# A change to a kernel

A Trainium2 kernel in Tile for eight cores. Each change is traced through the code before it is run; then its result is given, and at the end why.

## The inputs

From the reference program:

~~~python
D_MODEL = 2048
BATCH = 1
SEQ = 256
DEPTH = 1
N_META = 16
MIX_WIDTH = D_MODEL
POOL_WIDTH = MIX_WIDTH // 2
CONV_WIDTH = MIX_WIDTH - POOL_WIDTH
POOL_WINDOWS = (2, 4, 8, 16)
N_POOL_GROUPS = len(POOL_WINDOWS)
POOL_GROUP_DIM = POOL_WIDTH // N_POOL_GROUPS
CONV_HEADS = 8
CONV_KSIZE = 31
IN_WIDTH = POOL_WIDTH + 2 * CONV_WIDTH
PEER_HEADS = 8
PEER_NKEYS = 128
PEER_EXPERTS = PEER_NKEYS * PEER_NKEYS
PEER_QDIM = 256
PEER_HALF = PEER_QDIM // 2
PEER_TOPK = 16
PEER_ROWS = 16
RMS_EPS = 1e-6
LN_EPS = 1e-5
kernel_name = "hymba_pool_conformer_peer_block"
_drawn_inputs = setup_float32
def setup_float32(seed: int = 0) -> dict:
    key = jax.random.key(0)
    ks = jax.random.split(key, 20)
    f32 = jnp.float32
    D, L = D_MODEL, DEPTH
    def nrm(k, shape, scale):
        return jax.random.normal(k, shape, f32) * scale
    return {
        "x": nrm(ks[0], (BATCH, SEQ, D), 1.0),
        "meta_tokens": nrm(ks[1], (N_META, D), 1.0),
        "mix_norm_g": 1.0 + nrm(ks[2], (L, D), 0.02),
        "w_in": nrm(ks[3], (L, D, IN_WIDTH), D ** -0.5),
        "pool_w": nrm(ks[4], (L, N_POOL_GROUPS, POOL_GROUP_DIM, POOL_GROUP_DIM), POOL_GROUP_DIM ** -0.5),
        "pool_scale": 1.0 + nrm(ks[5], (L, POOL_WIDTH), 0.02),
        "conv_dw_w": nrm(ks[6], (L, CONV_KSIZE, CONV_WIDTH), CONV_KSIZE ** -0.5),
        "conv_dw_b": nrm(ks[7], (L, CONV_WIDTH), 0.02),
        "conv_ln_g": 1.0 + nrm(ks[8], (L, CONV_WIDTH), 0.02),
        "conv_ln_b": nrm(ks[9], (L, CONV_WIDTH), 0.02),
        "conv_pw_w": nrm(ks[10], (L, CONV_WIDTH, CONV_WIDTH), CONV_WIDTH ** -0.5),
        "conv_pw_b": nrm(ks[11], (L, CONV_WIDTH), 0.02),
        "w_out": nrm(ks[12], (L, MIX_WIDTH, D), MIX_WIDTH ** -0.5),
        "ffn_norm_g": 1.0 + nrm(ks[13], (L, D), 0.02),
        "peer_wq": nrm(ks[14], (L, D, PEER_HEADS * PEER_QDIM), D ** -0.5),
        "peer_keys": nrm(ks[15], (L, PEER_HEADS, 2, PEER_NKEYS, PEER_HALF), PEER_HALF ** -0.5),
        "peer_down": nrm(ks[16], (L, PEER_EXPERTS, D), D ** -0.5),
        "peer_up": nrm(ks[17], (L, PEER_EXPERTS, D), 0.5),
        "final_norm_g": 1.0 + nrm(ks[18], (D,), 0.02),
    }
def setup_float32(seed=0):
    import zlib
    import numpy as np
    out = dict(_drawn_inputs(seed))
    spreads = {}
    factors = {}
    for name, (base, spread) in spreads.items():
        noise = np.random.default_rng([zlib.crc32(name.encode()), seed]).standard_normal(out[name].shape)
        drawn = base * np.exp(spread * noise) if base else spread * noise
        out[name] = __import__('jax').numpy.asarray(drawn.astype(out[name].dtype))
    for name, factor in factors.items():
        out[name] = (out[name] * factor).astype(out[name].dtype)
    return out
def setup_inputs():
    return {k: jnp.asarray(v).astype(jnp.bfloat16) for k, v in setup_float32(0).items()}
~~~

## The kernel

This version passes the check below. Parts that the changes do not touch are left out, as marked.

~~~python
from contextlib import ExitStack
from concourse import mybir
import concourse.bass as bass
BF = mybir.dt.bfloat16
F32 = mybir.dt.float32
U32 = mybir.dt.uint32
ALU = mybir.AluOpType
AF = mybir.ActivationFunctionType
AX = mybir.AxisListType
X8 = ("core_a", "core_b", "hbm")
RG = [list(range(8))]
P = 128
D = 2048
T = 256
NM = 16
TT = T + NM
RMS_EPS = 1e-6
LN_EPS = 1e-5
NEG = -3.0e38
DEPTH = 3
BY_PE = (0, 1, 2, 3, 4, 5, 8, 9, 14)
RING = 6
def input_shard_spec():
    return {
        "conv_dw_w": (None, None, X8),
        "conv_dw_b": (None, X8),
        "pool_scale": (None, X8),
        "conv_pw_w": (None, None, X8),
        "conv_pw_b": (None, X8),
        "w_out": (None, None, X8),
        "ffn_norm_g": (None, X8),
        "final_norm_g": (X8,),
        "peer_wq": (None, None, X8),
        "peer_keys": (None, X8, None, None, None),
        "peer_down": (None, X8, None),
        "peer_up": (None, X8, None),
    }
def kernel(tc, ins, outs):
    nc = tc.nc
    out = outs[0]
    pid = nc.partition_id()
    grp = pid // 2
    half = pid % 2
    SYNC = mybir.DependencyInfo(mybir.DependencyClass.Sync, mybir.DependencyReason.DATA)
    chain = []
    class Ordered:
        def __init__(self, eng):
            self.eng = eng
        def __getattr__(self, op):
            f = getattr(self.eng, op)
            def call(*args, **kw):
                return tc.keep_in_program_order(f(*args, **kw))
            return call
    pe, dve, act_, pool, sp = (Ordered(e) for e in (nc.tensor, nc.vector, nc.scalar, nc.gpsimd, nc.sync))
    act_.preload_act_table(AF.Silu)
    def load(dst, src, paced=True, after=None):
        i = sp.dma_start(out=dst, in_=src)
        if after is not None:
            tc.add_manual_dep(i.ins, after.ins.name, SYNC, reason="leave the queues to an exchange")
        if paced:
            if len(chain) >= DEPTH:
                tc.add_manual_dep(i.ins, chain[-DEPTH].ins.name, SYNC, reason="pace loads")
            chain.append(i)
        return i
    with tc.sbuf_pool(name="persist", bufs=1) as pp:
        def T1(shape, dt, name):
            return pp.tile(shape, dt, name=name)
        f1 = [T1([P, 8, 130], F32, f"f1_{a}") for a in range(2)]
        b1 = [T1([P, 8, 256], BF, f"b1_{a}") for a in range(2)]
        f3 = [T1([P, 8, 130], F32, f"f3_{a}") for a in range(2)]
        bk = [T1([P, 3, P], BF, f"bk_{a}") for a in range(2)]
        p1 = [T1([P, 130], F32, f"p1_{a}") for a in range(2)]
        p3 = p1
        p2 = [T1([P, 256], BF, f"p2_{a}") for a in range(2)]
        pk = [T1([48, P], BF, f"pk_{a}") for a in range(2)]
        V16 = lambda t: t[:].bitcast(BF)
        dT = T1([P, 8, 2048], F32, "dT")
        dTv = dT[:].rearrange("p k e -> p (k e)").bitcast(BF).rearrange("p (k e two) -> p k e two", k=8, two=2)
        gel = [T1([P, 2048], BF, f"gel{a}") for a in range(2)]
        act = [T1([P, 16, P], BF, f"act{a}") for a in range(2)]
        wq = T1([P, 16, 256], BF, "wq")
        keysT = T1([P, 2, P], F32, "keysT")
        h2t = T1([P, 2, 256], F32, "h2t")
        gfin = T1([P, 256], BF, "gfin")
        rs3 = T1([P, 2], F32, "rs3")
        rsb = [T1([P, P], F32, f"rsb{a}") for a in range(2)]
        ident = T1([P, P], BF, "ident")
        identf = T1([P, P], F32, "identf")
        onesf = T1([P, P], F32, "onesf")
        onesb = T1([P, 1], BF, "onesb")
        iota = T1([P, P], BF, "iota")
        mhalf = T1([P, 4], F32, "mhalf")
        pool.memset(mhalf[:], -0.5)
        def rsqrt(ap, n):
            pool.tensor_tensor(ap, ap, mhalf[:, 0:n], ALU.pow)
        with tc.collective(replica_groups=RG, sems=16,
                           shared_outs=[t[:] for t in f1 + b1 + f3 + bk]) as cc, ExitStack() as ctx:
            sems = list(cc.sems)
            sent = {}
            def gather(dst, src, k, whole=None, form="R p f -> S p R f", sizes=None):
                n = sent[k][1] if k in sent else 0
                n += cc.remote_dma_broadcast_einops(dst, src, remote_sem=sems[k], repeat=form, sizes=sizes)
                sent[k] = whole if whole is not None else [dst], n
            def deal(dst, src, k):
                gather(dst, src, k, form="R (j c) f -> S (R j) c f", sizes={"c": 8, "j": 16})
            def scatter(dst, src, k):
                sent[k] = [dst], cc.remote_dma_broadcast_einops(dst, src, remote_sem=sems[k],
                                                              rearrange="R p S f -> S p R f")
            def arrive(k):
                dst, n = sent[k]
                cc.wait_inc(sems[k], n, acquire=dst)
            tail = ctx.enter_context(ExitStack())
            ptp = tail.enter_context(tc.psum_pool(name="ptp", bufs=2))
            with tc.psum_pool(name="pfl", bufs=2) as pfl, tc.psum_pool(name="pmm", bufs=4) as pmm:
                ring = []
                wqsrc = ins["peer_wq"][0].rearrange("(p k) x -> p k x", k=16)
                dnt = pp.tile([P, RING, 512], F32, name="dnt")
                evac = [0]
                late_loads = []
                first = []
                def slot(n):
                    return first[0][:, n % RING, :] if n < RING or 2 * RING <= n < 3 * RING else dnt[:, n % RING, :]
                def before(n):
                    return n - 2 * RING if n < 4 * RING else n - RING
                def last_read(n):
                    return n | 1 if n // 2 in BY_PE else n
                held = [True]
                evacuated = [None]
                def next_piece(after=None):
                    n = len(ring)
                    if n == 32:
                        return
                    if n // 2 in BY_PE:
                        i, b = n // 2, n % 2
                        load(slot(n).bitcast(BF), ins["peer_down"][0, i * P:(i + 1) * P, b * 1024:(b + 1) * 1024],
                             after=after)
                        ring.append(n)
                        return
                    src = ins["peer_down"][0, n * 64:(n + 1) * 64, :].rearrange("(g e) (q f) -> q e g f", g=2, q=4)
                    dst = slot(n).bitcast(BF).rearrange("p (g f) -> p g f", g=2)
                    for g in range(2):
                        load(dst[:, g], src[:, :, g], g == 1, after=after if g == 0 else None)
                    ring.append(n)
                def fill(cnt, engines="DA", defer=False):
                    todo = []
                    for _ in range(cnt):
                        n = evac[0]
                        if n == 32:
                            break
                        evac[0] += 1
                        src = dst = None
                        if n // 2 in BY_PE:
                            i, b = n // 2, n % 2
                            t = pfl.tile([P, 512], F32, name="tf")[:] if n % 2 else TP()[:].bitcast(F32)
                            both = first[0] if n < RING or 2 * RING <= n < 3 * RING else dnt
                            pairs = both[:, 2 * i % RING:2 * i % RING + 2, :].rearrange("p s f -> p (s f)")
                            pairs = pairs.rearrange("p (r c) -> p c r", c=8)
                            for k in range(4):
                                pe.transpose(t[:, k * P:(k + 1) * P], pairs[:, b * 4 + k], identf[:])
                            src = t.rearrange("p (k e) -> p k e", k=4)
                            dst = dT[:, b * 4:(b + 1) * 4, i * P:(i + 1) * P]
                        todo.append((n, src, dst, engines[n % len(engines)]))
                        if not defer:
                            drain(todo)
                    return todo
                def drain(todo):
                    while todo:
                        n, src, dst, eng = todo.pop(0)
                        if src is not None:
                            mark = act_.copy(dst, src) if eng == "A" else dve.tensor_copy(dst, src)
                        for g in range(2 if src is None else 0):
                            src = slot(n)[:, g * 256:(g + 1) * 256].rearrange("p (h j c) -> p c h j", h=2, c=8)
                            e = n * 64 + g * 32
                            mark = dve.transpose(out=dT[:, :, e:e + 32].rearrange("p c (h j) -> p c h j", h=2), in_=src)
                        while not held[0] and len(ring) < 32 and last_read(before(len(ring))) <= n:
                            next_piece()
                        if late_loads:
                            late_loads[0](2 if len(ring) < 32 else 4)
                        evacuated[0] = mark
                def MM():
                    return pmm.tile([P, 512], F32, name="mm")
                def TP():
                    return ptp.tile([P, 1024], BF, name="tp")
                hg = lambda a, k: V16(f3[a])[:, k // 2, (k % 2) * P:(k % 2 + 1) * P]
                def scores_q(a):
                    arrive(4 + a)
                    st3 = MM()
                    pe.matmul(st3[:, 0:1], f1[a][0:8, 0, 0:P], onesf[0:8, 0:1], start=True, stop=True)
                    dve.tensor_scalar(rs3[:, a:a + 1], st3[:, 0:1], 1.0 / D, RMS_EPS, ALU.mult, ALU.add)
                    rsqrt(rs3[:, a:a + 1], 1)
                    qT = pp.tile([P, 2, P], F32, name="qT")
                    pq = MM()
                    for q in range(2):
                        for k in range(16):
                            pe.matmul(pq[:, q * P:(q + 1) * P], wq[:, k, q * P:(q + 1) * P], hg(a, k),
                                             start=(k == 0), stop=(k == 15))
                    act_.copy(qT[:], pq[:, 0:256].rearrange("p (a b) -> p a b", a=2))
                    return qT
                def scores_s(a, qT):
                    s = pp.tile([P, 2, P], F32, name="s")
                    ps = MM()
                    for q in range(2):
                        pe.matmul(ps[:, q * P:(q + 1) * P], qT[:, q, :], keysT[:, q, :], start=True, stop=True)
                    act_.activation(s[:], ps[:, 0:256].rearrange("p (q n) -> p q n", q=2), AF.Copy,
                                         scale=rs3[:, a:a + 1])
                    return s
                def top16(vals, idx, src, tmp):
                    dve.max(out=vals[:, 0:8], in_=src)
                    dve.match_replace(tmp, vals[:, 0:8], src, NEG)
                    dve.max(out=vals[:, 8:16], in_=tmp)
                    dve.max_index(idx[:, 0:8], vals[:, 0:8], src)
                    dve.max_index(idx[:, 8:16], vals[:, 8:16], tmp)
# ... lines 213 to 215 left out
                work = T1([P, 256], F32, "work")
                def lists(a, s):
                    s2 = work[:].rearrange("p (q n) -> p q n", q=2)
                    for q in range(2):
                        top16(v[a][:, q], vi[a][:, q], s[:, q], s2[:, q])
# ... lines 221 to 223 left out
                def route_top(a):
                    cand = pp.tile([P, 256], F32, name="cand")
                    cand2 = work
                    dve.tensor_tensor(cand[:].rearrange("p (i j) -> p i j", i=16),
                                      v[a][:, 0, :].unsqueeze(2).to_broadcast([P, 16, 16]),
                                      v[a][:, 1, :].unsqueeze(1).to_broadcast([P, 16, 16]), ALU.add)
                    top16(tv[a][:], pos[a][:], cand[:], cand2[:])
                    nm = T1([P, 1], F32, f"nm{a}")
                    dve.tensor_scalar(nm[:], tv[a][:, 0:1], -0.5, None, ALU.mult)
                    return nm
# ... lines 234 to 257 left out
                def send_routes(a, t=None):
                    t = TP() if t is None else t
                    pe.transpose(t[0:48, 0:P], pack[a][:].rearrange("p v k -> p (v k)"), ident[:])
                    dve.tensor_copy(pk[a][:], t[0:48, 0:P])
                    n = 0
                    for w in range(3):
                        n += cc.remote_dma_broadcast_einops(bk[a][:, w, :], pk[a][w * 16:(w + 1) * 16, :],
                                                            remote_sem=sems[6 + a], repeat="R k t -> S (R k) t")
                    sent[6 + a] = [bk[a][:]], n
                GSs = wq[:].rearrange("p (a s h) t -> p a s (h t)", a=2, s=8)
                def gates_mine(a):
                    arrive(6 + a)
                    mine = T1([P, 3, 16], F32, f"mine{a}")
                    dve.tensor_copy(mine[:], bk[a][:, :, bass.ds(pid * 16, 16)])
                    return mine
                def gates_build(a, mine, t4):
                    A = pp.tile([P, 4, P], BF, name="A")
                    B = pp.tile([P, 4, P], BF, name="B")
                    for u in range(4):
                        tt = t4 * 4 + u
                        dve.tensor_scalar(A[:, u, :], iota[:], mine[:, 0, tt:tt + 1], mine[:, 2, tt:tt + 1],
                                          ALU.is_equal, ALU.mult)
                        (dve if u < 2 else pool).tensor_scalar(B[:, u, :], iota[:], mine[:, 1, tt:tt + 1], None,
                                                              ALU.is_equal)
                    return a, t4, A, B
                def gates(built, psum=MM):
                    a, t4, A, B = built
                    GSv = GSs[:, a].rearrange("p s (i t) -> p s i t", t=16)
                    pg = psum()
                    for u in range(4):
                        pe.matmul(pg[:, u * P:(u + 1) * P], B[:, u, :], A[:, u, :], start=True, stop=True)
                    act_.copy(GSv[:, :, :, t4 * 4:(t4 + 1) * 4].rearrange("p s i u -> p u s i"),
                              pg[:].rearrange("p (u s i) -> p u s i", u=4, s=8))
                def send_gates(a):
                    scatter(V16(f1[a])[:, :, 0:256], GSs[:, a], 8 + a)
                def hidden(a, j, ph=None):
                    us = (2, 3) if ph is not None else (0, 1)
                    ph = MM() if ph is None else ph
                    for u in us:
                        i = j * 4 + u
                        for k in range(16):
                            pe.matmul(ph[:, u * P:(u + 1) * P], dTv[:, k // 2, i * P:(i + 1) * P, k % 2], hg(a, k),
                                      start=(k == 0), stop=(k == 15))
                    return ph
                def gelu(a, j, ph):
                    pv = ph[:].rearrange("p (i t) -> p i t", i=4)
                    dve.tensor_tensor(pv, pv, rsb[a][:].unsqueeze(1).to_broadcast([P, 4, P]), ALU.mult)
                    act_.activation(gel[a][:, j * 512:(j + 1) * 512], ph[:], AF.Gelu)
                def spread_rs(a):
                    dgr = pp.tile([P, P], F32, name="dgr")
                    dve.tensor_scalar(dgr[:], identf[:], rs3[:, a:a + 1], None, ALU.mult)
                    pb = MM()
                    pe.matmul(pb[:, 0:P], onesf[:], dgr[:], start=True, stop=True)
                    act_.copy(rsb[a][:], pb[:, 0:P])
                def gated(a, h):
                    if h == 0:
                        arrive(8 + a)
                    G = V16(f1[a])[:, :, 0:256].rearrange("p r (i t) -> p i r t", t=16)
                    s = slice(h * 4, h * 4 + 4)
                    dve.tensor_tensor(
                        act[a][:, s].rearrange("p i (r t) -> p i r t", t=16),
                        gel[a][:, h * 512:(h + 1) * 512].rearrange("p (i r t) -> p i r t", i=4, t=16),
                        G[:, s], ALU.mult)
                with tc.sbuf_pool(name="early", bufs=1) as ep:
                    def E1(shape, dt, name):
                        return ep.tile(shape, dt, name=name)
                    junk = E1([P, 256], BF, "junk")
                    dve.memset(junk[:], 0.0)
                    def warm(n):
                        t = MM()
                        for _ in range(n):
                            pe.matmul(t[:, 0:256], junk[:, 0:P], junk[:], start=True, stop=True)
                    warm(15)
                    spare = lambda k: dT[:, k, 1024:2048].bitcast(BF)
# ... lines 332 to 350 left out
                    def small_loads():
                        for r0, n, ap in ((0, 8, ins["conv_ln_g"][0]), (8, 8, ins["conv_ln_b"][0]),
                                          (16, 1, ins["pool_scale"][0]), (17, 1, ins["conv_pw_b"][0]),
                                          (18, 2, ins["ffn_norm_g"][0].rearrange("(p two) -> two p", two=2))):
                            pool.dma_start(out=vr2[r0:r0 + n, :], in_=rows(ap, n))
                        pool.dma_start(out=gfin[:], in_=ins["final_norm_g"][:].unsqueeze(0).to_broadcast([P, 256]))
# ... lines 357 to 367 left out
                    pool.memset(onesf[:], 1.0)
                    pool.affine_select(out=identf[:], in_=onesf[:], compare_op=ALU.is_equal, fill=0.0, base=0,
                                            pattern=[[-1, P]], channel_multiplier=1)
                    pool.tensor_copy(ident[:], identf[:])
                    pool.memset(onesb[:], 1.0)
                    pool.iota(iota[:], pattern=[[1, P]], base=0, channel_multiplier=0,
                                   allow_small_or_imprecise_dtypes=True)
                    sel8 = E1([P, NM], F32, "sel8")
                    pool.memset(sel8[:], 1.0)
                    pool.affine_select(out=sel8[:], in_=sel8[:], compare_op=ALU.is_ge, fill=0.0, base=0,
                                            pattern=[[-8, NM]], channel_multiplier=1)
                    pool.affine_select(out=sel8[:], in_=sel8[:], compare_op=ALU.is_ge, fill=0.0, base=7,
                                            pattern=[[8, NM]], channel_multiplier=-1)
                    inv = E1([P, 4], F32, "inv")
# ... lines 382 to 388 left out
                    V = lambda c: vcol[:, c:c + 1]
# ... lines 390 to 396 left out
                    def stats(a):
                        if a == 0:
                            act_.activation(gel[1][:, 0:256], mt2[:], AF.Square, accum_out=ssq[:, 2:3])
                            pm_ = MM()
                            pe.matmul(pm_[0:NM, 0:1], sel8[:], ssq[:, 2:3], start=True, stop=True)
                            dve.tensor_scalar(rc[0:NM, 2:3], pm_[0:NM, 0:1], 1.0 / D, RMS_EPS, ALU.mult, ALU.add)
                            dve.tensor_scalar(rc[:, 0:1], ssq[:, 0:1], 1.0 / D, RMS_EPS, ALU.mult, ALU.add)
                            pool.tensor_tensor(rc[:, 0:3:2], rc[:, 0:3:2], mhalf[:, 0:2], ALU.pow)
                        else:
                            dve.tensor_scalar(rc[:, 1:2], ssq[:, 1:2], 1.0 / D, RMS_EPS, ALU.mult, ALU.add)
                            rsqrt(rc[:, 1:2], 1)
                    def spread(a):
                        if a == 0:
                            dve.tensor_scalar(dg[0:NM, 0:NM], identf[0:NM, 0:NM], rc[0:NM, 2:3], None, ALU.mult)
                        c0, c1 = (0, NM + P) if a == 0 else (NM + P, TT)
                        dve.tensor_scalar(dg[:, c1 - P:c1], identf[:], rc[:, a:a + 1], None, ALU.mult)
                        prs = MM()
                        pe.matmul(prs[:, 0:c1 - c0], onesf[:], dg[:, c0:c1], start=True, stop=True)
                        def end():
                            dve.tensor_copy(rstd[:, c0:c1], prs[:, 0:c1 - c0])
                        return end
# ... lines 418 to 455 left out
                    def taps(eng, k0, k1):
                        for k in range(k0, k1):
                            eng.tensor_scalar(diag[:, k, :], ident[:], V(16 + k), 0.5, ALU.mult, ALU.mult)
# ... lines 459 to 470 left out
                    S = E1([P, 4, TT], F32, "S")
                    sq = E1([P, T], BF, "sq")
                    pool.memset(glu[:, 0:30], 0.0)
                    def span(a):
                        return (0, NM + P) if a == 0 else (NM + P, TT)
                    def proj(a, j):
                        c0, c1 = span(a)
                        pj = MM()
                        for k in range(16):
                            pe.matmul(pj[:, 0:c1 - c0], win[j][:, k, :], xT[:, k, c0:c1], start=(k == 0), stop=(k == 15))
                        return pj[:, 0:c1 - c0]
                    def gated_in(a, pa, pg):
                        c0, c1 = span(a)
                        dve.tensor_tensor(xgn[:, c0:c1], pg, rstd[:, c0:c1], ALU.mult)
                        act_.activation(th[:, c0:c1], xgn[:, c0:c1], AF.Tanh, scale=0.5)
                        dve.tensor_tensor(xan[:, c0:c1], pa, rstd[:, c0:c1], ALU.mult)
                    def gated_out(a):
                        c0, c1 = span(a)
                        dve.scalar_tensor_tensor(glu[:, 30 + c0:30 + c1], th[:, c0:c1], 1.0, xan[:, c0:c1],
                                                 ALU.add, ALU.mult)
# ... lines 491 to 503 left out
                    def pooled_end(a):
                        t0 = NM + a * P
                        dve.scalar_tensor_tensor(
                            V16(p1[a])[:, 0:P], S[:, bass.ds(grp, 1), t0:t0 + P].rearrange("p o t -> p (o t)"),
                            isel[:], xp[:, t0:t0 + P], ALU.mult, ALU.subtract)
                        gather(f1[a][:, :, 0:64], p1[a][:, 0:64], a)
                    def conv(a, k0=0, k1=31, pcv=None):
                        t0 = NM + a * P
                        pcv = MM() if pcv is None else pcv
                        for k in range(k0, k1):
                            pe.matmul(pcv[:, 0:P], diag[:, k, :], glu[:, t0 + k:t0 + k + P],
                                      start=(k == 0), stop=(k == 30))
                        return pcv
                    def send_conv_begin(a, pcv):
                        pv = V16(p1[a])[:, P:2 * P]
                        act_.activation(pv, pcv[:, 0:P], AF.Identity, bias=V(47))
                        act_.activation(sq[:, a * P:(a + 1) * P], pcv[:, 0:P], AF.Square, bias=V(47))
                        def end():
                            pst = MM()
                            pe.matmul(pst[:, 0:1], pv, onesb[:], start=True, stop=True)
                            pe.matmul(pst[:, 1:2], sq[:, a * P:(a + 1) * P], onesb[:], start=True, stop=True)
                            dve.tensor_copy(p1[a][:, 128:130], pst[:, 0:2])
                            gather(f1[a][:, :, 64:130], p1[a][:, 64:130], a, [f1[a][:]])
                        return end
                    xres = E1([P, 2, T], BF, "xres")
                    def own_vectors():
                        tps = TP()
                        pe.transpose(tps[:, 0:20], vr2[:], ident[0:20, 0:20])
                        dve.tensor_copy(vcol[:, 48:68], tps[:, 0:20])
                    def own_tables():
                        t = TP()
                        for q in range(2):
                            pe.transpose(t[:, q * P:(q + 1) * P], keyt[:, q, :], ident[:])
                        act_.copy(keysT[:], t[:, 0:256].rearrange("p (a b) -> p a b", a=2))
                        t = TP()
                        for dt in range(2):
                            for a in range(2):
                                pe.transpose(t[:, (dt * 2 + a) * P:(dt * 2 + a + 1) * P],
                                                    xo[:, a, dt:256:2], ident[:])
                        dve.tensor_copy(xres[:], t[:, 0:512].rearrange("p (a b) -> p a b", a=2))
                    def mix_stats(a):
                        arrive(a)
                        st = E1([P, 2], F32, f"st{a}")
                        dve.tensor_reduce(st[:], f1[a][:, :, 128:130].rearrange("p r s -> p s r"), AX.X, ALU.add)
                        mu = E1([P, 2], F32, f"mu{a}")
                        m2 = E1([P, 1], F32, f"m2{a}")
                        dve.tensor_scalar(mu[:], st[:], 1.0 / 1024, None, ALU.mult)
                        dve.scalar_tensor_tensor(m2[:], mu[:, 0:1], mu[:, 0:1], mu[:, 1:2], ALU.mult, ALU.subtract)
                        dve.tensor_scalar(mu[:, 1:2], m2[:], -1.0, LN_EPS, ALU.mult, ALU.add)
                        rsqrt(mu[:, 1:2], 1)
                        dg2 = E1([P, 2, P], F32, f"dg2{a}")
                        poolg = E1([P, 2, P], BF, f"poolg{a}")
                        dve.tensor_scalar(dg2[:, 0, :], identf[:], mu[:, 0:1], None, ALU.mult)
                        dve.tensor_copy(poolg[:], V16(f1[a])[:, bass.ds(grp * 2, 2), 0:P])
                        return poolg, dg2, mu
                    def mix_scale(st):
                        dve.tensor_scalar(st[1][:, 1, :], identf[:], st[2][:, 1:2], None, ALU.mult)
                    def mix_bcast(a, st):
                        poolg, dg2, _ = st
                        pbc = MM()
                        pe.matmul(pbc[:, 0:256], onesf[:], dg2[:].rearrange("p a b -> p (a b)"), start=True, stop=True)
                        return poolg, pbc
                    def mix_pool(a, st):
                        pya = MM()
                        for j in range(2):
                            pe.matmul(pya[:, 0:P], pwl[:, j, :], st[0][:, j, :], start=(j == 0), stop=(j == 1))
                        act_.activation(p2[a][:, 0:P], pya[:, 0:P], AF.Copy, scale=V(64))
                        gather(b1[a][:, :, 0:P], p2[a][:, 0:P], 2 + a)
                    def mix_norm(a, st, r0, rn):
                        fb = V16(f1[a])[:, :, P:2 * P]
                        lnb = st[1][:, 0:256].rearrange("p (a b) -> p a b", a=2)
                        z = act[a][:].rearrange("p a b -> p (a b)").bitcast(F32).rearrange("p (r t) -> p r t", r=8)
                        cvn = gel[a][:, 0:1024].rearrange("p (r t) -> p r t", r=8)
                        r = slice(r0, r0 + rn)
                        dve.tensor_tensor(z[:, r], fb[:, r], lnb[:, 0:1, :].to_broadcast([P, rn, P]), ALU.subtract)
                        dve.tensor_tensor(z[:, r], z[:, r], lnb[:, 1:2, :].to_broadcast([P, rn, P]), ALU.mult)
                        for rr in range(r0, r0 + rn):
                            act_.activation(cvn[:, rr], z[:, rr], AF.Silu, scale=V(48 + rr), bias=V(56 + rr))
                        return cvn
                    def mix_out(a, cvn):
                        pyb = MM()
                        for k in range(8):
                            pe.matmul(pyb[:, 0:P], pww[:, k, :], cvn[:, k, :], start=(k == 0), stop=(k == 7))
                        dve.tensor_scalar(p2[a][:, P:2 * P], pyb[:, 0:P], V(65), None, ALU.add)
                        gather(b1[a][:, :, P:2 * P], p2[a][:, P:2 * P], 2 + a, [b1[a][:]])
                    xa0 = proj(0, 1)
                    spread(0)()
                    taps(dve, 20, 27)
                    small_loads()
                    warm(2)
                    xg0 = proj(0, 2)
                    gated_in(0, xa0, xg0)
                    taps(dve, 27, 29)
                    gated_out(0)
                    taps(dve, 29, 31)
                    xp0 = proj(0, 0)
                    pcv0 = conv(0)
                    end0 = send_conv_begin(0, pcv0)
                    act_.activation(gel[0][:, 0:D], xt[1], AF.Square, accum_out=ssq[:, 1:2])
                    pooled(0, xp0, dve)
                    mark = transposes(1, end0)
                    for n in range(1, 8):
                        if n == 6:
                            for q in range(4):
                                load(wo[:, 4 * q:4 * q + 4], wosrc[:, 4 * q:4 * q + 4])
                        next_piece(mark if n == 1 else None)
                    own_vectors()
                    xa1 = proj(1, 1)
                    warm(3)
                    spread1 = spread(1)
                    xg1 = proj(1, 2)
                    h2own = E1([P, 2, T], F32, "h2own")
                    sqh = E1([P, 2, T], BF, "sqh")
                    def project(a, pieces, middle=None):
                        arrive(2 + a)
                        cs = slice(a * P, (a + 1) * P)
                        pv = V16(p3[a])
                        for dt in range(2):
                            ph = MM()
                            h2 = ph[:, 0:P]
                            pe.matmul(h2, ident[:], xres[:, dt, cs], start=True, stop=False)
                            for k in range(16):
                                rhs = b1[a][:, k, 0:P] if k < 8 else b1[a][:, k - 8, P:2 * P]
                                pe.matmul(h2, wo[:, k, dt:256:2], rhs, start=False, stop=(k == 15))
                            dve.tensor_scalar(pv[:, dt * P:(dt + 1) * P], h2, V(66 + dt), None, ALU.mult)
                            act_.activation(sqh[:, dt, cs], h2, AF.Square)
                            if dt == 0:
                                deal(f3[a][:, :, 0:64], p3[a][:, 0:64], 4 + a)
                                if middle:
                                    middle()
                            act_.copy(h2own[:, dt, cs], h2)
                        fill(pieces, "A")
                        deal(f3[a][:, :, 64:128], p3[a][:, 64:128], 4 + a)
                        pst = MM()
                        for dt in range(2):
                            pe.matmul(pst[0:1, 0:P], onesb[:], sqh[:, dt, cs], start=(dt == 0), stop=(dt == 1))
                        row = p2[a][0:1, :].bitcast(F32)
                        dve.tensor_copy(row, pst[0:1, 0:P])
                        gather(f1[a][0:8, 0, 0:P], row, 4 + a, [f3[a][:], f1[a][:]], form="R p f -> S (R p) f")
                    def residual(a):
                        cs = slice(a * P, (a + 1) * P)
                        pr = MM()
                        for dt in range(2):
                            pe.transpose(pr[:, dt * P:(dt + 1) * P], h2own[:, dt, cs], identf[:])
                        act_.copy(h2t[:, a, :].rearrange("p (c two) -> p two c", two=2),
                                  pr[:, 0:256].rearrange("p (two c) -> p two c", two=2))
                    mix0 = mix_stats(0)
                    spread1()
                    mix_scale(mix0)
                    mix0 = mix_bcast(0, mix0)
                    gated_in(1, xa1, xg1)
                    mix_pool(0, mix0)
                    xp1 = proj(1, 0)
                    cvn0 = mix_norm(0, mix0, 0, 2)
                    mix_norm(0, mix0, 2, 2)
                    gated_out(1)
                    pooled(1, xp1, pool)
                    mix_norm(0, mix0, 4, 4)
                    pooled_end(1)
                    pcv1 = conv(1)
                    todo = fill(2, "D", True)
                    drain(todo[:1])
                    mix_out(0, cvn0)
                    end1 = send_conv_begin(1, pcv1)
                    end1()
                    drain(todo[1:])
                    for q in range(4):
                        load(wq[:, 4 * q:4 * q + 4], wqsrc[:, 4 * q:4 * q + 4], after=evacuated[0] if q == 0 else None)
                    while len(ring) < 2 * RING + 2:
                        next_piece()
                    held[0] = False
                    own_tables()
                    fill(3, "AD")
                    fill(1, "A")
                    mix1 = mix_stats(1)
                    project(0, 1, lambda: mix_scale(mix1))
                    mix1 = mix_bcast(1, mix1)
                    residual(0)
                    mix_pool(1, mix1)
                    cvn1 = mix_norm(1, mix1, 0, 2)
                    mix_norm(1, mix1, 2, 2)
                    mix_norm(1, mix1, 4, 4)
                    todo = fill(1, "D", True)
                    warm(5)
                    q0 = scores_q(0)
                    todo += fill(2, "AD", True)
                    mix_out(1, cvn1)
                    s0 = scores_s(0, q0)
                    spread_rs(0)
                    drain(todo)
                    act_.preload_act_table(AF.Gelu)
                    lists(0, s0)
                    h00 = hidden(0, 0)
                    project(1, 2)
                    fill(2)
                    hidden(0, 0, h00)
                    fill(2)
                    fill(2, "A")
                    gelu(0, 0, h00)
                    residual(1)
                    fill(2, "A")
                    fill(2)
                with tc.sbuf_pool(name="late", bufs=1, reuse_waits="tile") as lp:
                    def L1(shape, dt, name):
                        return lp.tile(shape, dt, name=name)
                    ups = [L1([P, D], BF, f"up{i}") for i in range(16)]
                    up_pieces = iter([(i, b) for i in range(16) for b in range(2)])
                    def load_ups(n):
                        for _ in range(n):
                            i, b = next(up_pieces, (None, None))
                            if i is not None:
                                load(ups[i][:, b * 1024:(b + 1) * 1024],
                                     ins["peer_up"][0, i * P:(i + 1) * P, b * 1024:(b + 1) * 1024])
                    late_loads.append(load_ups)
                    load_ups(8)
                    q1 = scores_q(1)
                    s1 = scores_s(1, q1)
                    route(0, route_top(0))
                    h01 = hidden(0, 1)
                    hidden(0, 1, h01)
                    h10 = hidden(1, 0)
                    send_routes(0)
                    spread_rs(1)
                    gelu(0, 1, h01)
                    hidden(1, 0, h10)
                    fill(2)
                    gelu(1, 0, h10)
                    h11 = hidden(1, 1)
                    hidden(1, 1, h11)
                    lists(1, s1)
                    fill(2)
                    gelu(1, 1, h11)
                    h02 = hidden(0, 2)
                    mine0 = gates_mine(0)
                    g = gates_build(0, mine0, 0)
                    hidden(0, 2, h02)
                    gates(g)
                    g = gates_build(0, mine0, 1)
                    fill(2)
                    gelu(0, 2, h02)
                    h12 = hidden(1, 2)
                    gates(g)
                    g = gates_build(0, mine0, 2)
                    hidden(1, 2, h12)
                    gates(g)
                    g = gates_build(0, mine0, 3)
                    gelu(1, 2, h12)
                    fill(2, "A")
                    gates(g)
                    send_gates(0)
                    fill(2)
                    h03 = hidden(0, 3)
                    nm1 = route_top(1)
                    hidden(0, 3, h03)
                    gelu(0, 3, h03)
                    h13 = hidden(1, 3)
                    for h in range(4):
                        gated(0, h)
                    hidden(1, 3, h13)
                    gelu(1, 3, h13)
                    route(1, nm1)
                    load_ups(32)
                    fin = [act[a][:].rearrange("p i t -> p (i t)") for a in range(2)]
            tail.close()
            with tc.psum_pool(name="pup", bufs=8, reuse_waits="tile") as pu:
                def U():
                    return pu.tile([P, 512], F32, name="u", tag="u")
                acc = [[U() for c in range(4)]]
                pgs = [U() for _ in range(2)]
                acc.append([U() for c in range(4)])
                by4 = lambda t: t[:].rearrange("p (s d) -> p s d", s=4)
                def up(a, i0, i1, cs=range(4)):
                    for i in range(i0, i1):
                        for c in cs:
                            rhs = ups[i][:].rearrange("p (s two d) -> p two s d", s=8, two=2)[:, c // 2, c % 2 * 4:c % 2 * 4 + 4]
                            if a == 0:
                                rhs = ups[i][:, c * 512:(c + 1) * 512]
                            pe.matmul(by4(acc[a][c]) if a else acc[a][c][:], act[a][:, i, :], rhs,
                                      start=(i == 0), stop=(i == 15))
                def evacuate(a, cs):
                    for c in cs:
                        if c % 2:
                            act_.copy(gel[a][:, c * 512:(c + 1) * 512], acc[a][c][:])
                        else:
                            dve.tensor_copy(gel[a][:, c * 512:(c + 1) * 512], acc[a][c][:])
                def partials(h):
                    if h == 0:
                        evacuate(1, (0, 1))
                    else:
                        act_.copy(gel[1][:, 1024:1536], acc[1][2][:])
                        dve.tensor_copy(gel[1][:, 1536:1792], acc[1][3][:, 0:256])
                        act_.copy(gel[1][:, 1792:2048], acc[1][3][:, 256:512])
                    scatter(b1[1][:, :, h * P:(h + 1) * P],
                            gel[1][:, h * 1024:(h + 1) * 1024].rearrange("p (s d) -> p s d", s=8), 11 + 3 * h)
                def summed(a, k, c0, c1, sums, scaled):
                    arrive(k)
                    psm = U()
                    for r in range(8):
                        pe.matmul(psm[:, 0:c1 - c0], ident[:], b1[a][:, r, c0:c1], start=(r == 0), stop=(r == 7))
                    h2 = h2t[:, a, c0:c1]
                    dve.tensor_tensor(h2, psm[:, 0:c1 - c0], h2, ALU.add)
                    act_.activation(gel[0][:, 0:c1 - c0], h2, AF.Square, accum_out=sums)
                    dve.tensor_tensor(scaled, h2, gfin[:, c0:c1], ALU.mult)
                def combine0():
                    summed(0, 10, 0, 256, p3[0][:, 128:129], V16(p3[0])[:, 0:256])
                    gather(f3[0][:, :, 0:129], p3[0][:, 0:129], 12)
                def combine(h):
                    c = 65 * h
                    summed(1, 11 + 3 * h, h * P, h * P + P, p3[1][:, c + 64:c + 65], V16(p3[1])[:, 2 * c:2 * c + P])
                    gather(f3[1][:, :, c:c + 65], p3[1][:, c:c + 65], 13 + 2 * h)
                def total(a, k, col, name):
                    arrive(k)
                    st = pp.tile([P, 1], F32, name=name)
                    dve.tensor_reduce(st[:], f3[a][:, :, col:col + 1].rearrange("p r s -> p s r"), AX.X, ALU.add)
                    return st
                def store(a, eng, issue, r0, r1, st):
                    if a == 0:
                        src = V16(f3[0])[:, r0:r1, 0:256]
                        dst = fin[0][:, r0 * 256:r1 * 256].rearrange("p (r d) -> p r d", d=256)
                    else:
                        src = V16(f3[1])[:, r0:r1].rearrange("p r (h x) -> p r h x", h=2)[:, :, :, 0:P]
                        dst = fin[1][:, r0 * 256:r1 * 256].rearrange("p (r h d) -> p r h d", h=2, d=P)
                    if eng is act_:
                        act_.activation(dst, src, AF.Copy, scale=st[:])
                    else:
                        dve.tensor_scalar(dst, src, st[:], None, ALU.mult)
                    issue.dma_start(out=out[0, a * P:(a + 1) * P, r0 * 256:r1 * 256], in_=fin[a][:, r0 * 256:r1 * 256])
                up(0, 0, 4)
                send_routes(1, pgs[0][:].bitcast(BF))
                up(0, 4, 8)
                mine1 = gates_mine(1)
                for t4 in range(4):
                    g = gates_build(1, mine1, t4)
                    up(0, 8 + t4, 9 + t4)
                    gates(g, lambda: pgs[t4 % 2])
                send_gates(1)
                up(0, 12, 16)
                for h in range(4):
                    gated(1, h)
                evacuate(0, range(4))
                scatter(b1[0][:], gel[0][:].rearrange("p (s d) -> p s d", s=8), 10)
                up(1, 0, 16, (0, 1))
                partials(0)
                combine0()
                up(1, 0, 6, (2, 3))
                combine(0)
                up(1, 6, 16, (2,))
                up(1, 6, 16, (3,))
                st = total(0, 12, 128, "st90")
                dve.tensor_scalar(st[:], st[:], 1.0 / D, RMS_EPS, ALU.mult, ALU.add)
                rsqrt(st[:], 1)
                store(0, dve, sp, 0, 4, st)
                store(0, act_, act_, 4, 8, st)
                st0 = total(1, 13, 64, "st91")
                dve.tensor_scalar(st0[:], st0[:], 1.0 / D, RMS_EPS, ALU.mult, ALU.add)
                partials(1)
                idle = U()
                for _ in range(14):
                    pe.matmul(idle[:, 0:256], ident[:], act[1][:, 0:2, :].rearrange("p i t -> p (i t)"), start=True, stop=True)
                combine(1)
                st = total(1, 15, 129, "st92")
                dve.tensor_scalar(st[:], st[:], 1.0 / D, st0[:], ALU.mult, ALU.add)
                rsqrt(st[:], 1)
                store(1, dve, sp, 0, 2, st)
                store(1, act_, act_, 6, 8, st)
                store(1, dve, sp, 2, 6, st)
~~~

## The check

Each version is built for the chip and then run in the instruction-level simulator with its race detector on. The run must end, and the outputs must be finite and agree with the reference within bounds. A version can fail by a data race, a semaphore race, a deadlock, NaN or inf, wrong values, a read of memory that it has not written, or a refusal by the build. The simulator fills memory that was never written with NaN and refuses most reads of bytes that still belong to an earlier tile. Tile gives a tile its slot at its first write; tiles of one tag take their slots in the order in which the code first writes them, while other ready work may be reordered; a deadlock over slots is found when the kernel is built.

## Change 1, to the kernel above

~~~diff
--- before.py
+++ after.py
@@ -18,7 +18,7 @@
 LN_EPS = 1e-5
 NEG = -3.0e38
 DEPTH = 3
-BY_PE = (0, 1, 2, 3, 4, 5, 8, 9, 14)
+BY_PE = (0, 1, 2, 3, 8)
 RING = 6
 def input_shard_spec():
     return {
@@ -686,23 +686,22 @@
                     todo = fill(1, "D", True)
                     warm(5)
                     q0 = scores_q(0)
-                    todo += fill(2, "AD", True)
                     mix_out(1, cvn1)
                     s0 = scores_s(0, q0)
                     spread_rs(0)
                     drain(todo)
+                    fill(4)
                     act_.preload_act_table(AF.Gelu)
+                    h00 = hidden(0, 0)
+                    project(1, 0)
                     lists(0, s0)
-                    h00 = hidden(0, 0)
-                    project(1, 2)
                     fill(2)
                     hidden(0, 0, h00)
                     fill(2)
                     fill(2, "A")
                     gelu(0, 0, h00)
                     residual(1)
-                    fill(2, "A")
-                    fill(2)
+                    fill(4)
                 with tc.sbuf_pool(name="late", bufs=1, reuse_waits="tile") as lp:
                     def L1(shape, dt, name):
                         return lp.tile(shape, dt, name=name)
@@ -729,32 +728,30 @@
                     fill(2)
                     gelu(1, 0, h10)
                     h11 = hidden(1, 1)
+                    mine0 = gates_mine(0)
+                    g = gates_build(0, mine0, 0)
                     hidden(1, 1, h11)
-                    lists(1, s1)
-                    fill(2)
+                    gates(g)
+                    g = gates_build(0, mine0, 1)
                     gelu(1, 1, h11)
                     h02 = hidden(0, 2)
-                    mine0 = gates_mine(0)
-                    g = gates_build(0, mine0, 0)
+                    gates(g)
+                    g = gates_build(0, mine0, 2)
                     hidden(0, 2, h02)
                     gates(g)
-                    g = gates_build(0, mine0, 1)
+                    g = gates_build(0, mine0, 3)
                     fill(2)
                     gelu(0, 2, h02)
                     h12 = hidden(1, 2)
                     gates(g)
-                    g = gates_build(0, mine0, 2)
+                    send_gates(0)
                     hidden(1, 2, h12)
-                    gates(g)
-                    g = gates_build(0, mine0, 3)
+                    fill(4)
                     gelu(1, 2, h12)
-                    fill(2, "A")
-                    gates(g)
-                    send_gates(0)
-                    fill(2)
                     h03 = hidden(0, 3)
+                    lists(1, s1)
+                    hidden(0, 3, h03)
                     nm1 = route_top(1)
-                    hidden(0, 3, h03)
                     gelu(0, 3, h03)
                     h13 = hidden(1, 3)
                     for h in range(4):
~~~

### Trace

1. The diff, hunk by hunk.
 - `BY_PE` shrinks from (0,1,2,3,4,5,8,9,14) to (0,1,2,3,8). Indices 4, 5, 9, 14 (pieces 8–11, 18, 19, 28, 29) move from PE transposes to `dve.transpose`. It touches the slots of `dnt`, `dT`, tags `tf` and `tp`, and the load layout.
 - In the early pool, `todo += fill(2, "AD", True)` goes and `fill(4)` comes after `drain(todo)`. `lists(0, s0)` moves behind `project(1, 0)`, and the last two fills become `fill(4)`.
 - In the late pool, the gates of half 0 move earlier, `send_gates(0)` moves before `hidden(1, 2, h12)`, `lists(1, s1)` moves after `h03 = hidden(0, 3)`, `route_top(1)` moves after its second half, and the fills are redistributed.

2. Total fill count. The early pool before `project(0, ...)` has fill(2), fill(3), fill(1): n = 0–5. `project(0, 1, ...)` takes 6. `fill(1, "D", True)` takes 7. `fill(4)` takes 8–11. `project(1, 0)` takes none. Then fill(2) gives 12–13, fill(2) 14–15, fill(2,"A") 16–17, fill(4) 18–21. In the late pool the first kept `fill(2)` (after `hidden(1, 0, h10)`) gives 22–23, the next `fill(2)` 24–25, and `fill(4)` 26–29. Two pieces, 30–31, are still needed.
 The old count is 2+3+1+1+1+2 = 10, then 2, 2, 2, 2, 2, 2 = 22, then late fills 2, 2, 2, 2, 2 = 32. The old late fills are: after `hidden(1, 0, h10)`, after `lists(1, s1)`, before `gelu(0, 2, h02)`, `fill(2, "A")`, and the `fill(2)` after `send_gates(0)`. The new late fills as listed are 2+2+4 = 8.

3. That leaves the question of the early total after the change: 2+3+1+1+1 = 8 (n = 0–7), fill(4) = 12, fill(2) = 14, fill(2) = 16, fill(2,"A") = 18, fill(4) = 22. Late: 2 → 24, 2 → 26, 4 → 30. The hunk gap between `residual(1)` and the next hunk holds printed code: `load_ups(8)`, `scores_q(1)`, `scores_s(1, q1)`, `route(0, ...)`, two hidden pairs, `send_routes(0)`, `spread_rs(1)`, `gelu(0, 1, h01)`, `hidden(1, 0, h10)`, `fill(2)`. No other fill is printed there. The partly hidden `route`, lines 234 to 257, could contain a fill only unseen; the old sum of exactly 32 says none is needed.

4. Recount of the old early part, to be sure: `fill(2,"D",True)` 2; `fill(3,"AD")` 5; `fill(1,"A")` 6; `project(0, 1)` 7; `fill(1,"D",True)` 8; `fill(2,"AD",True)` 10; `project(1, 2)` 12; `fill(2)` 14; `fill(2)` 16; `fill(2,"A")` 18; `fill(2,"A")` 20; `fill(2)` 22. Late 10 makes 32, which closes exactly. The new early part also ends at 22: 8 + 4 + 0 + 2 + 2 + 2 + 4. The new late part is 24, 26, 30. Pieces 30 and 31 are never filled.

5. Does anything else fill them? `fill` is the only place that increments `evac[0]` and the only source of drained todos. `load_ups` and `next_piece` only load. After the hunk come `gated`, `route(1, nm1)`, `load_ups(32)`, then the up phase, with no fill in the printed lines. So `dT[:, :, 1920:2048]` gets no expert columns: piece 30 writes e = 1920 to 1983 and piece 31 writes 1984 to 2047.

6. Who reads them? `hidden(a, 3)` has `i = j*4 + u`. For u = 3, i = 15, which reads `dTv[:, k // 2, 1920:2048, k % 2]`. `hidden(0, 3, h03)` passes `ph`, so `us = (2, 3)`, and it reads i = 14 (1792–1919, pieces 28 and 29, filled) and i = 15. The read of i = 15 precedes any write of those columns by a fill.

7. What lies in those bytes? `spare = lambda k: dT[:, k, 1024:2048].bitcast(BF)` shows columns 1024–2047 of `dT` lent to earlier data, and lines 332 to 350, which decide which k and columns, are left out. `dT` is one persistent tile of its own, so no earlier tile owns the bytes. Either some were written as scratch (finite values of x, weights or staged pieces, read as experts), or some rows k were never written and hold NaN. `first[0]` is also a buffer whose definition is unseen. Both possibilities lead to a failure; which one depends on coverage of all eight k.

8. Coverage of the spare. Each k gives 1024 fp32 columns, 2048 bf16 per partition, as wide as a D = 2048 row, and `xt[1]`, squared into `gel[0][:, 0:D]`, has this width. The known early staging is `xt` (two rows), `win` for three j of 16×128 = 2048 bf16 each, `wo` of 16×256 = 4096, `pww` and `first[0]` of 6×512 fp32 = 3072 columns. `xt` 2, `win` 3, `wo` 2 and `pww` half or so make about eight rows, so a full occupation is plausible. The printed lines do not settle it. If all are written, the result is finite and wrong.

9. Magnitude under the finite case. For i = 15, 128 of the 2048 experts of each core have wrong hidden values, on all eight cores, one sixteenth of all experts. The gates choose 16 experts for each of 8 heads per token, 128 per token, so about 8 per token use a wrong activation. `peer_up` is drawn with scale 0.5, so the error is sizeable against the output: roughly a sixteenth of the expert sum's energy replaced. Stale normalised-scale data or weights give gelu of another size, and x rows of scale 1 give dot products tens of times too large. That is beyond plausible bounds.

10. The other places. New ring accounting: `last_read(n)` uses the same BY_PE as loads and fills. With `len(ring)` 14 when `held[0]` clears, piece 14 waits on `before(14)` = 2, and `last_read(2)` = 3. Piece 18 shares `first[0]` no longer: 18 is outside 12–17, so it uses `dnt` slot 0, with `before(18)` = 6, and `last_read(6)` = 7. Piece 24 has `before` = 18, `last_read(18)` = 18, drained in order. Every 32 pieces load: piece 31 needs 25 drained, reached by n = 25. A pair transposed by PE (n = 16, 17) reads slots 4 and 5 together, both loaded.

11. Moved reads. `mine0 = gates_mine(0)` follows `send_routes(0)` and still arrives on 6 before reading `bk[0]`. `gates` writes `GSs`, a view of `wq`; the last reader, `scores_q(1)`, is earlier. `send_gates(0)` writes remote `f1[0]`, and the arrival of routes from all cores orders it as before. `lists(1, s1)` precedes `route_top(1)`, and `work` is reused after `route(0, ...)`. `late_loads` is merely called for fewer pieces, and all of `ups` is still loaded.
 The order `project(1, 0)` before `lists(0, s0)` and `h00` held in `mm` (four buffers) across `project`'s two `ph` and one `pst` fits: tiles `h00`, ph, ph, pst, as before.

12. Weighing. The missing pieces 30 and 31 are certain on every schedule. Stale but written scratch in `dT` gives finite wrong values; an unwritten row would instead be refused as an uninitialised read or give NaN. Since the upper columns of `dT` serve as staging for several full rows, stale finite data is the likeliest content. The forecast is wrong values, with the unwritten read next.

Verdict before the run: it gives wrong values (chance of passing: 4 in 100).

### Result

The version read memory that it had not written, or went out of bounds.

~~~text
concourse.bass_interp.WorkerFailure: Worker process crashed during simulation: 1 (exit code 1), 2 (exit code 1), 3 (exit code 1), 4 (exit code 1), 5 (exit code 1), 6 (exit code 1), 7 (exit code 1), 8 (exit code 1)
Worker 1 raised RuntimeError: Attempt to read data for sbuf tensor dT_119 (id: 20) accessed memory that's partially uninitialized
(The other workers' errors are in this exception's `raised`, and on stderr.)
~~~

## Trying a fix

Steps 4 to 6 found it: the fills stop at 30 of 32. The message's `dT_119`, "partially uninitialized", is `dT`, whose columns 1920 to 2047 pieces 30 and 31 should fill before `hidden(0, 3, h03)`. Widening the last `fill(4)` supplies both.

~~~diff
--- before.py
+++ after.py
@@ -747,5 +747,5 @@
                     send_gates(0)
                     hidden(1, 2, h12)
-                    fill(4)
+                    fill(6)
                     gelu(1, 2, h12)
                     h03 = hidden(0, 3)
~~~

The late fills become 2, 2 and 6, so `evac[0]` goes from 22 to 32 before either half of `hidden(0, 3)`. Piece 30 is loaded once 24 is drained and piece 31 once 25 is, both earlier than the `fill(6)`. Pieces 26 to 31 take the Vector transpose and need no PSUM tile. `load_ups` ends harmlessly when its iterator is empty. What remains is a fault in the reordered gates or lists that the crash hid; the printed order shows none. Chance of passing: 91 in 100.

The patched version passed the check.

The pass confirms that two more pieces before `h03` are enough; the patched version was not run on a chip. The patch cures the fault and adds no wait beyond those pieces. It keeps the whole change, but `gelu(1, 2, h12)` now queues on Vector behind six pieces instead of four. By the count, a separate `fill(2)` after that `gelu` and before `h03` would also supply them (not run). The moved gates and lists passed only together.

## Why change 1 failed

The rule comes from the code: all 32 pieces must be in `dT` before `hidden(0, 3, h03)` reads i = 15 over all eight rows. Before the change, ten late pieces on top of 22 protected that read. The unwritten-read message also means that the early staging left some of the bytes read unwritten. A chip would most likely compute with whatever those columns hold and give wrong values (not run).

The trace in hindsight. Steps 2 to 6 found the missing pieces, and the count holds. The forecast went wrong in steps 8 and 12, which chose "stale finite data" because full occupation is "plausible". The sum there adds 2 + 3 + 2 + a half and leaves out `first[0]`, three more rows, which the sentence before it names. No printed line shows which of those buffers lie in `dT`.

Step 7 already held the better test: a finite result needs every one of eight rows written over 1920–2047, while one gap suffices for the other outcome. The loop `for k in range(16)` in `hidden` touches all eight rows, and the simulator traps never-written bytes, so the unwritten read deserved the first rank.

Step 10's "shares `first[0]` no longer" is also loose: `slot` did not change, and piece 18 was in `dnt` before as well.

To carry over. When a change redistributes calls that consume a fixed number of pieces, total them against that number and against each reader. If pieces are missing from a buffer that also served as scratch, ask whether every byte read was ever written before forecasting stale finite values.
